# A change to a kernel

A Trainium2 kernel in raw Bass. Each change is traced through the code before it is run; then its result is given, and at the end why.

## The inputs

From the reference program:

~~~python
D_MODEL = 1024
BATCH = 1
SEQ = 1024
DEPTH = 1
N_ATT_HEADS = 8
ATT_HEAD_DIM = 128
KV_LORA = 256
IDX_HEADS = 8
IDX_DIM = 64
TOPK_MAX = 256
Q_BLOCK = 128
N_RET_HEADS = 4
RET_QK_DIM = 128
RET_V_DIM = 256
RET_CHUNK = 128
N_GROUPS = 4
EXPERTS_PER_GROUP = 4
N_EXPERTS = N_GROUPS * EXPERTS_PER_GROUP
EXPERT_FF = 256
TOP_K_EXPERTS = 2
EPS = 1e-6
ATT_Q_W = N_ATT_HEADS * ATT_HEAD_DIM
RET_QK_W = N_RET_HEADS * RET_QK_DIM
RET_V_W = N_RET_HEADS * RET_V_DIM
SPLITS = (ATT_Q_W, KV_LORA, IDX_HEADS * IDX_DIM, IDX_DIM, IDX_HEADS,
          RET_QK_W, RET_QK_W, RET_V_W, RET_V_W, D_MODEL, D_MODEL)
IN_WIDTH = sum(SPLITS)
kernel_name = "hybrid_dsa_retention_hmoe_block"
_drawn_inputs = setup_inputs
def setup_inputs(seed: int = 0) -> dict:
    key = jax.random.key(seed)
    ks = jax.random.split(key, 24)
    L = DEPTH
    f32 = jnp.float32
    def nrm(k, shape, fan_in):
        return jax.random.normal(k, shape, f32) * (fan_in ** -0.5)
    def gain(k, shape):
        return 1.0 + 0.02 * jax.random.normal(k, shape, f32)
    return {
        "x": jax.random.normal(ks[0], (BATCH, SEQ, D_MODEL), f32),
        "norm1_g": gain(ks[1], (L, D_MODEL)),
        "w_in": nrm(ks[2], (L, D_MODEL, IN_WIDTH), D_MODEL),
        "kv_norm_g": gain(ks[3], (L, KV_LORA)),
        "w_kv_up": nrm(ks[4], (L, KV_LORA, 2 * ATT_HEAD_DIM), KV_LORA),
        "q_norm_g": gain(ks[5], (L, ATT_HEAD_DIM)),
        "k_norm_g": gain(ks[6], (L, ATT_HEAD_DIM)),
        "idx_k_norm_g": gain(ks[7], (L, IDX_DIM)),
        "ret_norm_g": gain(ks[8], (L, N_RET_HEADS, RET_V_DIM)),
        "w_att_branch": nrm(ks[9], (L, ATT_Q_W, D_MODEL), ATT_Q_W),
        "w_ret_branch": nrm(ks[10], (L, RET_V_W, D_MODEL), RET_V_W),
        "w_out": nrm(ks[11], (L, D_MODEL, D_MODEL), D_MODEL),
        "norm2_g": gain(ks[12], (L, D_MODEL)),
        "w_group_router": nrm(ks[13], (L, D_MODEL, N_GROUPS), D_MODEL),
        "b_group_router": 0.01 * jax.random.normal(ks[14], (L, N_GROUPS), f32),
        "w_expert_router": nrm(ks[15], (L, D_MODEL, N_EXPERTS), D_MODEL),
        "b_expert_router": 0.01 * jax.random.normal(ks[16], (L, N_EXPERTS), f32),
        "w_exp_gate": nrm(ks[17], (L, N_EXPERTS, D_MODEL, EXPERT_FF), D_MODEL),
        "w_exp_up": nrm(ks[18], (L, N_EXPERTS, D_MODEL, EXPERT_FF), D_MODEL),
        "w_exp_down": nrm(ks[19], (L, N_EXPERTS, EXPERT_FF, D_MODEL), EXPERT_FF),
    }
def setup_inputs(seed=0):
    import zlib
    import numpy as np
    out = dict(_drawn_inputs(seed))
    spreads = {}
    factors = {'kv_norm_g': 4.135,
     'q_norm_g': 4.737,
     'k_norm_g': 7.95,
     'ret_norm_g': 21.436,
     'b_group_router': 15.638,
     'b_expert_router': 45.068,
     'norm2_g': 6.763}
    for name, (base, spread) in spreads.items():
        noise = np.random.default_rng([zlib.crc32(name.encode()), seed]).standard_normal(out[name].shape)
        drawn = base * np.exp(spread * noise) if base else spread * noise
        out[name] = __import__('jax').numpy.asarray(drawn.astype(out[name].dtype))
    for name, factor in factors.items():
        out[name] = (out[name] * factor).astype(out[name].dtype)
    return out
~~~

## The kernel

This version passes the check below. Parts that the changes do not touch are left out, as marked.

~~~python
from contextlib import ExitStack
import numpy as np
import concourse.bass as bass
from concourse import mybir
ALU = mybir.AluOpType
ACT = mybir.ActivationFunctionType
F32 = mybir.dt.float32
F32R = mybir.dt.float32r
I32 = mybir.dt.int32
U32 = mybir.dt.uint32
X = mybir.AxisListType.X
P = 128
S = 1024
D = 1024
NT = S // P
KT = D // P
HA, DH = 8, 128
KVL = 256
HI, DI = 8, 64
TOPK = 256
HR, DK, DV = 4, 128, 256
NG, EPG, NE, FF = 4, 4, 16, 256
# ... lines 23 to 25 left out
BANK = 512
# ... lines 27 to 33 left out
C_RG = C_RV + HR * DV
C_GA = C_RG + HR * DV
C_GR = C_GA + D
KVW = KVL + DI + HI
K_ID = 0
# ... lines 39 to 49 left out
NTILE = S * 2 // P + NE - 1
# ... lines 51 to 58 left out
GC = [g ** P for g in GAMMA]
# ... lines 60 to 87 left out
        self.at = {}
    def use(self, name, bank, n=1):
        before = sorted({self.released[b] for b in range(bank, bank + n)} - {None})
        self.count[bank] += 1
        for b in range(bank, bank + n):
            self.released[b] = (bank, self.count[bank])
        self.at[name] = (bank, self.count[bank], before)
    def col(self, name):
        return self.at[name][0] * BANK
    def wait_free(self, eng, name):
        for b, n in self.at[name][2]:
            eng.wait_ge(self.free[b], n)
    def wait_full(self, eng, name):
        eng.wait_ge(self.full[self.at[name][0]], self.at[name][1])
    def wait_read(self, eng, name):
        eng.wait_ge(self.free[self.at[name][0]], self.at[name][1])
    def filled(self, inst, name):
        inst.then_inc(self.full[self.at[name][0]], 1)
    def read(self, inst, name):
        inst.then_inc(self.free[self.at[name][0]], 1)
class Seq:
    def __init__(self, eng, sem):
        self.eng, self.sem, self.n = eng, sem, 0
# ... lines 111 to 120 left out
        self.n, self.half, self.parity = n, n // 2, n % 2
# ... lines 122 to 130 left out
def program(nc, w, scratch, out):
    ctx = ExitStack()
    with ctx:
        def sem(name):
            return ctx.enter_context(nc.semaphore(name))
# ... lines 136 to 146 left out
        small = sb("small", [P, 512])
# ... lines 148 to 156 left out
        NR, NH = 4, 4
# ... lines 158 to 172 left out
        def r1t(name, shape, off, dt=F32):
            return sb(name, shape, dt, at=r1 + 4 * off)
# ... lines 175 to 192 left out
        ro = r1t("ro", [P, NT, DV], 11008)
        gate = r1t("gate", [P, NT, 2 * DV], 13056)
        rT = r1t("rT", [P, S], 17408)
        rT_odd = [sb("rT_odd0", [P, BANK], at=up_at), r1t("rT_odd1", [P, BANK], 18432)]
        junk2 = r1t("junk2", [P, DV], 18432 + BANK)
# ... lines 198 to 211 stand in the diff
        sig = [r1t(f"sig{i}", [P, 4, S], i * 4096) for i in range(4)]
        a_raw = [sb(f"a_raw{i}", [P, S], at=v_at + i * 4096) for i in range(2)]
# ... lines 214 to 251 left out
        ident = cst[:, K_ID:K_ID + P]
        G1, GKV, GK, GKI, GRT, GQ = 0, 8, 10, 11, 12, 20
        S_QR = 432
        q_dram, att_dram, ret_dram = scratch["q"], scratch["att"], scratch["ret"]
        n2_dram = scratch["n2"]
# ... lines 257 to 262 left out
        s_dve, s_act, s_pool = sem("dve_seq"), sem("act_seq"), sem("pool_seq")
# ... lines 264 to 267 left out
        kT_hi_done, qT_hi_done = sem("kT_hi_done"), sem("qT_hi_done")
        q0_stored, q0_squares, q1_stored, q_squares = sem("q0_stored"), sem("q0_squares"), sem("q1_stored"), sem("q_squares")
        sT_done, state_done, ret_stored = sem("sT_done"), sem("state_done"), sem("ret_stored")
        o_mu, o_var, o_rstd, o_done = sem("o_mu"), sem("o_var"), sem("o_rstd"), sem("o_done")
# ... lines 272 to 277 stand in the diff
        mixed, mix_hi, mix_lo = sem("mixed"), sem("mix_hi"), sem("mix_lo")
# ... lines 279 to 293 left out
        def cols(src, c0, n, at=0):
            return (src, c0, n, at)
        wi = w["w_in"]
        blocks = [
            ("kv", "R", [cols(wi, C_KV, KVL, 0), cols(wi, C_KI, DI + HI, KVL)]),
            ("qi", "C", [cols(wi, C_QI, BANK)]),
        ]
        def gate_block(p):
            return (f"gate{p}", "R", [cols(wi, C_RG + p * BANK, BANK)])
        def head_block(h):
            return (f"head{h}", "H", [cols(wi, C_RQ + h * DK, DK, 0), cols(wi, C_RK + h * DK, DK, DK),
                                      cols(wi, C_RV + h * DV, DV, 2 * DK)])
        def q_block(b):
# ... lines 307 to 315 stand in the diff
        blocks += [(name, "M", [cols(w["w_out"], c * BANK, BANK)]) for name, c in (("wo0", 0), ("wo1a", 1), ("wo1b", 1))]
        OUT_TILES = {"wo0": range(NT), "wo1a": range(4), "wo1b": range(4, NT)}
        number = {name: i for i, (name, _, _) in enumerate(blocks)}
        chunks = [(i, k) for i in range(len(blocks)) for k in range(KT)]
        def pieces(c):
            i, k = chunks[c]
# ... lines 322 to 327 stand in the diff
        for c, (i, k) in enumerate(chunks):
# ... lines 329 to 337 left out
            for slot_at, _, _, _ in mine:
# ... lines 339 to 345 stand in the diff
            name, k = blocks[chunks[c][0]][0], chunks[c][1]
            return s2_kept[k] if name == "m6" else w_raw[raws[c][0][0]]
# ... lines 348 to 361 left out
        bk = Banks(full, free)
# ... lines 363 to 365 left out
        for half in range(2):
# ... lines 367 to 373 left out
        for half in range(2):
# ... lines 375 to 391 left out
        def use_phase2(h):
            for i in range(4):
                bk.use(("ro", h, i), i)
# ... lines 395 to 420 stand in the diff
            if LAG <= m < STEPS + LAG:
                for i in range((m - LAG) // HA // 4 + 1):
                    bk.use(("pT", m - LAG, i), 4 + i)
            if pv_at(m) and pv_at(m)[2] == 0:
# ... lines 425 to 431 stand in the diff
        for t in range(4):
# ... lines 433 to 448 left out
        def bank(name, n=BANK):
            c = bk.col(name)
            return ps[:, c:c + n]
        def used(c):
            if isinstance(used_at[c], int):
                return chunk_used, used_at[c]
            b, n, _ = bk.at[used_at[c]]
            return full[b], n
# ... lines 457 to 463 left out
        block = ctx.enter_context(nc.Block())
        @block.sync
        def _(sp):
            def load_chunk(c):
                for slot_at, piece, _, before in raws[c]:
                    if before >= 0:
                        sp.wait_ge(lo_ready, before + 1)
                    for src, row, c0, n, at in piece:
                        sp.dma_start(w_raw[slot_at][:, at:at + n],
                                     src[row * P:(row + 1) * P, c0:c0 + n]).then_inc(w_in[slot_at], 16)
            for t in range(NT):
                sp.dma_start(xin[:, t, :], w["x"][t * P:(t + 1) * P, :]).then_inc(x_in[t], 16)
                if t == 3:
                    sp.dma_start(cst[:], w["cst"]).then_inc(const_in, 16)
# ... lines 478 to 485 stand in the diff
                    bk.wait_full(sp, ("qT", t - 2, 1))
                    sp.dma_start(qrow[t % 2][:].rearrange("p h d -> p (h d)"),
# ... lines 488 to 500 stand in the diff
                for g in range(2):
                    bk.wait_read(sp, ("pv", t, g))
                sp.dma_start(att_dram.rearrange("(h p) s -> p h s", p=P)[:, :, t * P:(t + 1) * P],
# ... lines 504 to 510 stand in the diff
                load_chunk(number["ba0"] * KT + n)
                if n >= 2:
                    sp.wait_ge(a_lo_ready, n - 1)
                else:
                    sp.wait_ge(lo_ready, (number["m7"] + 1) * KT)
                src = att_dram if name[:2] == "ba" else ret_dram
                sp.dma_start(a_raw[n % 2][:], src[k * P:(k + 1) * P, :]).then_inc(a_in[n % 2], 16)
# ... lines 518 to 571 left out
        def _(pe):
            mm, tr = nc.tensor.matmul, nc.tensor.transpose
            def three(out, a, b, first, last, skip=False):
# ... lines 575 to 590 stand in the diff
                            bk.wait_free(pe, (name, b))
# ... lines 592 to 737 left out
            def turn(h):
                pe.wait_ge(o_done, h + 1)
                for j in range(2):
                    for half in range(2):
                        name = ("rT", h, j, half)
                        bk.wait_free(pe, name)
                        for t in range(4):
# ... lines 745 to 759 stand in the diff
                    nk = (t + 1) * P
                    name = ("lg", m)
                    bk.wait_free(pe, name)
                    if h % 4 == 0:
                        bk.wait_read(pe, ("qT", t, h // 4))
                    c = bk.col(name)
# ... lines 766 to 772 stand in the diff
                    t, h = divmod(m - LAG, HA)
                    pe.wait_ge(p_done, m - LAG + 1)
# ... lines 775 to 780 left out
                if pv_at(m):
                    t, g, part = pv_at(m)
                    name = ("pv", t, g)
                    if part == 0:
                        bk.wait_free(pe, name)
                        for i in range(t // 4 + 1):
                            bk.wait_read(pe, ("pT", HA * t + 4 * g + 3, i))
                    for kt in range(part * (t + 1) // 4, (part + 1) * (t + 1) // 4):
                        last = mm(bank(name), kvu[:, kt, DH:2 * DH], pT[:, kt, g], start=kt == 0, stop=kt == t)
                    if part == 3:
# ... lines 791 to 797 stand in the diff
                pe.wait_ge(h_gained[c], t + 1)
# ... lines 799 to 955 left out
        def _(act):
            seq = Seq(act, s_act)
            A = nc.scalar.activation
            def hi(c):
                if c >= len(chunks):
                    return
                width = width_of(c)
                if c in summed:
                    act.wait_ge(sums_done, summed.index(c) + 1)
                else:
                    act.wait_ge(w_in[raws[c][0][0]], landed[c])
                if c >= NH:
                    act.wait_ge(*used(c - NH))
                nc.scalar.copy(w_hi[c % NH][:, :width], split_from(c)[:, :width]).then_inc(hi_ready, 1)
# ... lines 970 to 1059 left out
            def out_head(h):
                if h == 2:
                    act.wait_ge(q0_stored, 16 * NT)
                for b in range(8):
# ... lines 1064 to 1069 left out
                    else:
# ... lines 1071 to 1085 stand in the diff
                for h in range(4):
                    col = S_QR + HA * t + h
                    inst = A(junk2[:, h % 2 * P:(h % 2 + 1) * P], qst0[t][:, h * DH:(h + 1) * DH], ACT.Square,
                             accum_out=small[:, col:col + 1])
                    if h == 3:
                        inst.then_inc(q0_squares, 1)
                        act.wait_ge(q0_squares, t + 1)
# ... lines 1093 to 1109 left out
            def out_phase2(h):
                if h:
                    act.wait_ge(full[7], bk.at[("rT", h - 1, 1, 1)][1])
                for i in range(4):
                    name = ("ro", h, i)
                    bk.wait_full(act, name)
                    for s in range(2):
                        c = 2 * i + s
# ... lines 1118 to 1131 stand in the diff
                    if h:
# ... lines 1133 to 1141 left out
                    if j:
                        for half in range(2):
                            act.dma_start(rows[:, half * BANK:(half + 1) * BANK], dst[half]).then_inc(ret_stored, 16)
                    else:
                        act.dma_start(rows, rT[:]).then_inc(ret_stored, 16)
            def out_block(name):
                for k in range(KT):
                    hi(number[name] * KT + k + NH - 1)
                    if name == "gate1":
# ... lines 1151 to 1170 stand in the diff
                    nk = (t + 1) * P
                    bk.wait_read(act, ("lg", m))
                    A(prob[h % 4][:, :nk], prob[h % 4][:, :nk], ACT.Exp, bias=small[:, 128 + h:129 + h],
                      scale=-1.0, accum_out=small[:, 144 + h:145 + h]).then_inc(ex_done, 1)
# ... lines 1175 to 1185 left out
                if LAG - 1 <= m < STEPS + LAG - 1:
                    t, h = divmod(m - LAG + 1, HA)
                    g = h // 4
                    for i in range(t // 4 + 1):
# ... lines 1190 to 1195 stand in the diff
                if n >= len(act_chunks):
                    return
                act.wait_ge(a_in[n % 2], 16 * (n // 2 + 1))
                if n >= 2:
                    c = number["ba0"] * KT + n - 2
                    act.wait_ge(*used(c))
                else:
                    act.wait_ge(t_lo, 16)
                nc.scalar.copy(a_hi[n % 2][:], a_raw[n % 2][:]).then_inc(a_hi_ready, 1)
            def turned_sum(n, k):
# ... lines 1206 to 1239 stand in the diff
                nc.scalar.copy(n_hi[:, f, hs], sig[2 + f // 4][:, f % 4, hs]).then_inc(mix_hi, 1)
# ... lines 1241 to 1352 left out
        def _(dve):
# ... lines 1354 to 1416 left out
            def out_phase1(h):
                for half in range(2):
                    bk.wait_read(dve, ("sc", h, half))
                V.tensor_tensor(sT[:], sT[:], cst[:, K_RM + h * P:K_RM + (h + 1) * P].unsqueeze(1).to_broadcast([P, NT, P]),
                                ALU.mult).then_inc(sT_done, 1)
                for i in range(4):
                    bk.wait_read(dve, ("kvs", h, i))
                for c in range(1, NT - 1):
                    inst = V.scalar_tensor_tensor(state[:, c, :], state[:, c - 1, :], GC[h], state[:, c, :], ALU.mult, ALU.add)
                    if c == NT - 2:
                        inst.then_inc(state_done, 1)
                    else:
                        seq(inst)
            def out_phase2(h):
                dve.wait_ge(o_rstd, h + 1)
                for c in range(NT):
                    inst = V.tensor_scalar(ro[:, c, :], ro[:, c, :], small[:, 104 + c:105 + c], small[:, 120 + c:121 + c], ALU.add, ALU.mult)
                seq(inst)
                V.tensor_tensor(ro[:], ro[:], gate[:, :, h % 2 * DV:(h % 2 + 1) * DV], ALU.mult).then_inc(o_done, 1)
# ... lines 1436 to 1444 stand in the diff
                    seq(V.max(m8, sc))
                    seq(V.match_replace(sc, m8, sc, TAKEN))
            for t in range(NT):
                nk = (t + 1) * P
                sc = dist[:, tile_off(t):tile_off(t) + nk]
                if nk <= TOPK:
                    seq(V.tensor_scalar(sc, cst[:, K_REL:K_REL + nk], float(-t * P), None, ALU.add))
# ... lines 1452 to 1478 stand in the diff
                    nk = (t + 1) * P
                    name = ("lg", m)
                    bk.wait_full(dve, name)
                    c = bk.col(name)
# ... lines 1483 to 1490 stand in the diff
                if m >= 1:
# ... lines 1492 to 1530 left out
            def build(n, k):
# ... lines 1532 to 1545 left out
                inst.then_inc(t_built, 1)
                dve.wait_ge(t_built, 4 * n + k + 1)
            def turned_lo_sum(n, k):
                q, at = ((0, 1), (0, 0), (1, 0), (0, 1))[n], f_sum[(1, 0, 0, 1)[n]]
                dve.wait_ge(t_hi, 4 * n + k + 1)
# ... lines 1551 to 1558 stand in the diff
                    out, old = {"m6": (c12, c21), "m7": (c22, c21), "m4": (c21, c21), "m5": (c22, c22), "m3": (c12, c12)}.get(name, (None, None))
# ... lines 1560 to 1584 stand in the diff
                    sr = sig[2 + f // 4][:, f % 4, hs]
                    V.tensor_tensor(sr, sr, sig[f // 4][:, f % 4, hs], ALU.add).then_inc(mixed, 1)
# ... lines 1587 to 1592 left out
            for n, (name, k) in enumerate(act_chunks):
                a_part(n + 1)
# ... lines 1595 to 1601 stand in the diff
# ... lines 1602 to 1698 left out
            NS = 2 * NT
# ... lines 1700 to 1774 left out
        def _(pool):
            seq = Seq(pool, s_pool)
            G = nc.gpsimd
# ... lines 1778 to 1786 left out
            def lo(c):
                if c >= len(chunks):
                    return
                width = width_of(c)
                pool.wait_ge(hi_ready, c + 1)
                G.tensor_tensor(w_lo[c % NH][:, :width], split_from(c)[:, :width], w_hi[c % NH][:, :width].bitcast(F32),
                                ALU.subtract).then_inc(lo_ready, 1)
# ... lines 1794 to 1808 left out
            def scale_q(t0, n):
                qr = small[:, S_QR + HA * t0:S_QR + HA * (t0 + n)]
                rstd(qr, qr, n * HA, DH)
                qr = qr.rearrange("p (t h) -> p t h", h=HA)
                pool.wait_ge(const_in, 16 * 2)
                seq(G.tensor_tensor(qr, qr, cst[:, K_SI:K_SI + HA].unsqueeze(1).to_broadcast([P, n, HA]), ALU.mult))
            def scale_rows(t):
# ... lines 1816 to 1831 stand in the diff
                G.tensor_tensor(sT[:], sT[:], cst[:, K_RM + h * P:K_RM + (h + 1) * P].unsqueeze(1).to_broadcast([P, NT, P]),
# ... lines 1833 to 1844 left out
            def means(h):
                for i in range(4):
                    bk.wait_read(pool, ("ro", h, i))
                G.tensor_scalar(small[:, 104:112], small[:, 96:104], -1.0 / DV, 0.0, ALU.mult, ALU.add).then_inc(o_mu, 1)
            def scales(h):
                pool.wait_ge(o_var, h + 1)
                rstd(small[:, 120:128], small[:, 112:120], NT, DV, (o_rstd, 1))
                pool.wait_ge(o_rstd, h + 1)
            def norm_rows(cs):
                for c in cs:
                    inst = G.tensor_scalar(ro[:, c, :], ro[:, c, :], small[:, 104 + c:105 + c], small[:, 120 + c:121 + c], ALU.add, ALU.mult)
# ... lines 1856 to 1862 stand in the diff
                    if name in norm_in:
# ... lines 1864 to 1870 left out
                    if name in states_in:
                        if k == 3:
                            mask_scores(states_in[name])
                        if k == 4:
# ... lines 1875 to 1889 stand in the diff
                gs = slice(4 * g, 4 * g + 4)
                pool.wait_ge(h_half_sq, NT)
# ... lines 1892 to 1898 stand in the diff
                if k == 3:
# ... lines 1900 to 1932 left out
def kernel(**inputs):
# ... lines 1934 to 1943 left out
    for name, (src, shape) in shapes.items():
# ... lines 1945 to 1958 left out
    scratch = {n: nc.dram_tensor(f"{n}_dram", (S, D), F32, kind=SCRATCH).ap() for n in ("q", "att", "ret", "n2")}
# ... lines 1960 to 1963 left out
~~~

## The check

Each version is built for the chip and then run in the instruction-level simulator with its race detector on. The run must end, and the outputs must be finite and agree with the reference within bounds. A version can fail by a data race, a semaphore race, a deadlock, NaN or inf, wrong values, a read of memory that it has not written, or a refusal by the build. The simulator fills memory that was never written with NaN and refuses most reads of bytes that still belong to an earlier tile.

## Change 1, to the kernel above

~~~diff
--- before.py
+++ after.py
@@ -198,14 +198,17 @@
         stmp = r1t("stmp", [P, DV], 17152)
         qst0 = [r1t(f"qst0_{t}", [P, BANK], at) for t, at in
                 enumerate([i * BANK for i in range(2)] + [3072 + i * BANK for i in range(4)] + [7168 + i * BANK for i in range(2)])]
-        qst1 = [None, None] + [r1t(f"qst1_{i}", [P, BANK], at) for i, at in
-                               enumerate((6144, 3072, 3072 + BANK, 9216, 9216 + BANK, 9216 + 2 * BANK))]
-        q_sq = [r1t(f"q_sq{i}", [P, 4, DH], 7168 + i * BANK) for i in range(2)]
+        qst1 = [None] + [r1t(f"qst1_{t + 1}", [P, BANK], at) for t, at in
+                         enumerate([2048 + i * BANK for i in range(6)] + [7680])]
+        q_sq = r1t("q_sq", [P, 4, DH], 7168)
         qrow = [r1t(f"qrow{i}", [P, HA, DH], i * D) for i in range(2)]
         qT_hi = [r1t(f"qT_hi{i}", [P, HA, P], 2048 + i * D, F32R) for i in range(2)]
         qT_lo = [[sb(f"qT_lo{2 * i + g}", [P, 4, P], F32R, at=at) for g, at in enumerate(pair)] for i, pair in enumerate(
             [(wr_at + 4 * BANK * (NR - 1), wr_at + 4 * BANK * (NR + NH - 1)),
              (wr_at + 4 * BANK * (NR + 2 * NH - 1), r1 + 4 * 18432)])]
+        qT_lo_first = [r1t(f"qT_lo_first{g}", [P, 4, P], 4096 + g * S + BANK, F32R) for g in range(2)]
+        u1_kept = r1t("u1_kept", [P, 4, BANK], 8192)
+        c11_kept = r1t("c11_kept", [P, 4, BANK], 13312)
         prob = [r1t(f"prob{i}", [P, S], 4096 + i * S) for i in range(4)]
         pT = r1t("pT", [P, NT, 2, 4 * P], 8192)
         aT = [r1t(f"aT{i}", [P, HA, P], 16384 + i * D) for i in range(2)]
@@ -272,6 +275,7 @@
         q_in, q_scaled = [sem(f"q_in{i}") for i in range(2)], sem("q_scaled")
         ex_done, p_done = sem("ex_done"), sem("p_done")
         att_stored = [sem(f"att_stored{i}") for i in range(2)]
+        u1_out, c11_out, u1_in, c11_in = (sem(n) for n in ("u1_out", "c11_out", "u1_in", "c11_in"))
         a_in = [sem(f"a_in{i}") for i in range(2)]
         sums_done, t_built, t_hi, t_lo, gates_on = (sem(n) for n in ("sums_done", "t_built", "t_hi", "t_lo", "gates_on"))
         a_hi_ready, a_lo_ready = sem("a_hi_ready"), sem("a_lo_ready")
@@ -307,9 +311,11 @@
             return (f"q{b}", "R", [cols(wi, C_Q + b * BANK, BANK)])
         blocks += [gate_block(0), head_block(0), head_block(1), q_block(0),
                    gate_block(1), head_block(2), head_block(3), q_block(1)]
-        PRODUCTS = ("m1", "m2", "m6", "m7", "m4", "m5", "m3")
+        FIRST = ("ga", "gb")
+        REST = ("m6", "m7", "m4", "m5", "m3")
+        PRODUCTS = FIRST + REST
         blocks += [(name, "P", []) for name in PRODUCTS]
-        SOURCES = {"m1": ((0, 0),), "m2": ((0, 1),), "m6": ((0, 0), (1, 0), (1, 1)), "m7": ((0, 0), (1, 0)),
+        SOURCES = {"m6": ((0, 0), (1, 0), (1, 1)), "m7": ((0, 0), (1, 0)),
                    "m4": ((1, 1),), "m5": ((0, 0),), "m3": ((0, 1),)}
         for g, src in (("ba", w["w_att"]), ("br", w["w_ret"])):
             blocks += [(f"{g}{b}", "A", [cols(src, b * BANK, BANK)]) for b in range(2)]
@@ -322,6 +328,8 @@
             name = blocks[i][0]
             if name not in PRODUCTS:
                 return [[(src, k, c0, n, at) for src, c0, n, at in blocks[i][2]]]
+            if name in FIRST:
+                return [[(wi, k, (C_GA, C_GR)[FIRST.index(name)], BANK, 0)]]
             return [[(wi, 4 * q + k % 4, (C_GA, C_GR)[k // 4] + r * BANK, BANK, 0)] for r, q in SOURCES[name]]
         raws, landed, n_in, holder = [], [], [0] * (NR + NE_RAW), [-1] * (NR + NE_RAW)
         turn_of = 0
@@ -339,7 +347,8 @@
                 holder[slot_at] = c
             raws.append(mine)
             landed.append(mine[0][2])
-        m1 = number["m1"] * KT
+        ga, gb = number["ga"] * KT, number["gb"] * KT
+        products = [("gb", 0), ("gb", 1)] + [(name, g) for name in REST for g in range(2)]
         def width_of(c):
             return sum(p[3] for p in raws[c][0][1])
         def split_from(c):
@@ -395,26 +404,31 @@
         def use_turn(h):
             for j in range(2):
                 for half in range(2):
-                    bk.use(("rT", h, j, half), 4 + 2 * j + half)
+                    bk.use(("rT", h, j, half), (0 if h == HR - 1 else 4) + 2 * j + half)
+        def use_first(name):
+            for f in range(4):
+                bk.use((name, f), 4 + f)
+            if name == "ga":
+                for g in range(2):
+                    bk.use(("qT", 0, g), 2 + g)
+            for f in range(4):
+                bk.use((name, 4 + f), 4 + f)
         ret_order = [("block", "gate0"), ("block", "head0"), ("phase1", 0), ("block", "head1"), ("phase2", 0),
                      ("phase1", 1), ("block", "q0"), ("turn", 0), ("phase2", 1), ("block", "gate1"), ("turn", 1),
                      ("block", "head2"), ("phase1", 2), ("block", "head3"), ("phase2", 2), ("phase1", 3),
-                     ("turn", 2), ("phase2", 3), ("block", "q1"), ("turn", 3)]
+                     ("block", "q1"), ("turn", 2), ("phase2", 3), ("first", "ga"), ("turn", 3)]
         for what, n in ret_order:
-            {"block": use_block, "phase1": use_phase1, "phase2": use_phase2, "turn": use_turn}[what](n)
+            {"block": use_block, "phase1": use_phase1, "phase2": use_phase2, "turn": use_turn, "first": use_first}[what](n)
         STEPS = NT * HA
         LAG = 3
         def q_turned_at(m):
             t, h = divmod(m, HA)
             at = (3, 5) if t == 0 else (1, 4)
             return (t + 1, at.index(h)) if h in at and t + 1 < NT else None
-        RET_ROUND = 23
         def pv_at(m):
             if LAG + 4 <= m < STEPS + LAG + 4:
                 (t, h) = divmod(m - LAG - 4, HA)
                 return t, h // 4, h % 4
-        for g in range(2):
-            bk.use(("qT", 0, g), 6 + g)
         for m in range(STEPS + LAG + 4):
             if m < STEPS:
                 bk.use(("lg", m), 2 * (m % 2), 2)
@@ -425,7 +439,8 @@
                 bk.use(("pv", *pv_at(m)[:2]), 6)
             if q_turned_at(m):
                 bk.use(("qT", *q_turned_at(m)), 7)
-        for name in [b[0] for b in blocks[10:number["wo0"]]]:
+        use_first("gb")
+        for name in [b[0] for b in blocks[number["m6"]:number["wo0"]]]:
             use_block(name)
         for t in range(NT):
             bk.use(("wo0", t), t)
@@ -478,8 +493,7 @@
                     sp.dma_start(gains[:, 0:NGAIN], w["gains"]).then_inc(const_in, 16)
             for j in range(2):
                 sp.dma_start(w_up[:, j, :], w["w_kv_up"][j * P:(j + 1) * P, :]).then_inc(up_in, 16)
-            first = number["m1"] * KT + NR - 1
-            for c in range(min(first, len(chunks))):
+            for c in range(ga + 4):
                 load_chunk(c)
             def load_q(t):
                 if t >= 2:
@@ -488,13 +502,24 @@
                                  q_dram[t * P:(t + 1) * P, :]).then_inc(q_in[t % 2], 16)
                     return
                 bk.wait_full(sp, ("ro", HR - 2 + t, 3))
-                sp.dma_start(qrow[t][:, 0:4].rearrange("p h d -> p (h d)"),
-                             q_dram[t * P:(t + 1) * P, 0:BANK]).then_inc(q_in[t], 16)
+                rows = qrow[t][:].rearrange("p h d -> p (h d)")[:, 0:(1 + t) * BANK]
+                sp.dma_start(rows, q_dram[t * P:(t + 1) * P, 0:(1 + t) * BANK]).then_inc(q_in[t], 16)
             sp.wait_ge(q0_stored, 16 * NT)
             load_q(0)
+            for c in range(ga + 4, ga + KT):
+                load_chunk(c)
+            sp.wait_ge(q1_stored, 16 * (NT - 1))
             load_q(1)
-            sp.wait_ge(q1_stored, 16 * (NT - 2))
+            for c in range(gb, gb + NR - 1):
+                load_chunk(c)
             load_q(2)
+            kept_rows = [n2_dram[i * 4 * P:(i + 1) * 4 * P, 0:BANK].rearrange("(f p) s -> p f s", p=P) for i in range(2)]
+            for f in range(4):
+                bk.wait_read(sp, ("ga", f))
+            sp.dma_start(kept_rows[0], u1_kept[:]).then_inc(u1_out, 16)
+            for f in range(4):
+                bk.wait_read(sp, ("ga", 4 + f))
+            sp.dma_start(kept_rows[1], c11_kept[:]).then_inc(c11_out, 16)
             for t in range(NT):
                 if t + 3 < NT:
                     load_q(t + 3)
@@ -504,7 +529,11 @@
                              aT[t % 2][:]).then_inc(att_stored[t % 2], 16)
             sp.wait_ge(att_stored[0], 16 * NT // 2)
             sp.wait_ge(att_stored[1], 16 * NT // 2)
-            for c in range(first, number["ba0"] * KT):
+            sp.wait_ge(u1_out, 16)
+            sp.dma_start(sig[1][:, :, 0:BANK], kept_rows[0]).then_inc(u1_in, 16)
+            sp.wait_ge(c11_out, 16)
+            sp.dma_start(sig[0][:, :, 0:BANK], kept_rows[1]).then_inc(c11_in, 16)
+            for c in range(gb + NR - 1, number["ba0"] * KT):
                 load_chunk(c)
             sp.wait_ge(ret_stored, 48 * HR)
             for n, (name, k) in enumerate(act_chunks):
@@ -575,16 +604,27 @@
                 mm(out, a[0], b[0], start=first, stop=False, skip_group_check=skip)
                 mm(out, a[0], b[1], start=False, stop=False, skip_group_check=skip)
                 return mm(out, a[1], b[0], start=False, stop=last, skip_group_check=skip)
+            def turn_q(t, g):
+                pe.wait_ge(q_scaled, t + 1)
+                bk.wait_free(pe, ("qT", t, g))
+                for s in range(4):
+                    last = tr(bank(("qT", t, g))[:, s * P:(s + 1) * P], qrow[t % 2][:, 4 * g + s, :], ident)
+                bk.filled(last, ("qT", t, g))
             def product(name):
                 i = number[name]
-                starts = name in ("m1", "m6", "m5")
-                q = {"m1": (0, 0), "m2": (1, 0), "m6": (0, 1), "m7": (0, 0), "m4": (1, 0), "m5": (0, 1), "m3": (1, 1)}[name]
+                starts = name in ("m6", "m5")
+                q = {"m6": (0, 1), "m7": (0, 0), "m4": (1, 0), "m5": (0, 1), "m3": (1, 1)}.get(name)
                 turns = {"m6": 0, "m7": 4, "m4": 8, "m5": 12}
                 for k in range(KT):
                     c = i * KT + k
                     pe.wait_ge(lo_ready, c + 1)
                     if name in turns and k < 4:
                         pe.wait_ge(t_lo, turns[name] + k + 1)
+                    if name in FIRST:
+                        q, starts = (k // 4, 0), k < 4
+                    if name == "ga" and k == 4:
+                        for g in range(2):
+                            turn_q(0, g)
                     for f in range(4):
                         b = 4 * (k // 4) + f
                         if k % 4 == 0:
@@ -745,15 +785,7 @@
                             last = tr(bank(name)[:, t * P:(t + 1) * P], ro[:, 4 * half + t, j * P:(j + 1) * P], ident)
                         bk.filled(last, name)
             for what, n in ret_order:
-                {"block": gemm, "phase1": phase1, "phase2": phase2, "turn": turn}[what](n)
-            def turn_q(t, g):
-                pe.wait_ge(q_scaled, t + 1)
-                bk.wait_free(pe, ("qT", t, g))
-                for s in range(4):
-                    last = tr(bank(("qT", t, g))[:, s * P:(s + 1) * P], qrow[t % 2][:, 4 * g + s, :], ident)
-                bk.filled(last, ("qT", t, g))
-            turn_q(0, 0)
-            turn_q(0, 1)
+                {"block": gemm, "phase1": phase1, "phase2": phase2, "turn": turn, "first": product}[what](n)
             for m in range(STEPS + LAG + 4):
                 if m < STEPS:
                     t, h = divmod(m, HA)
@@ -766,7 +798,7 @@
                     for k0 in range(0, nk, BANK):
                         n = min(BANK, nk - k0)
                         last = three(ps[:, c + k0:c + k0 + n].rearrange("p (t k) -> p t k", k=P),
-                                     (qT_hi[t % 2][:, h, :], qT_lo[t % 2][h // 4][:, h % 4, :]),
+                                     (qT_hi[t % 2][:, h, :], (qT_lo[t % 2] if t else qT_lo_first)[h // 4][:, h % 4, :]),
                                      (kT_hi[:, k0:k0 + n].rearrange("p (t k) -> p t k", k=P), kT_lo[:, k0 // P:(k0 + n) // P]), True, True)
                     bk.filled(last, name)
                 if LAG <= m < STEPS + LAG:
@@ -791,7 +823,7 @@
                         bk.filled(last, name)
                 if q_turned_at(m):
                     turn_q(*q_turned_at(m))
-            for name in [b[0] for b in blocks[10:number["wo0"]]]:
+            for name in [b[0] for b in blocks[number["gb"]:number["wo0"]]]:
                 gemm(name)
             def turn_h(t, c):
                 name = ("hT", t, c)
@@ -1071,15 +1103,13 @@
                         dst = rv[h % 2][:, 2 * (b - 4):2 * (b - 4) + 2, :].rearrange("p t d -> p (t d)")
                     bk.read(nc.scalar.copy(dst, bank(name)), name)
             def out_q(b):
-                if b == 1:
-                    bk.wait_full(act, ("ro", HR - 1, 3))
-                places = [qrow[t][:, 4:8].rearrange("p h d -> p (h d)") if b == 1 and t < 2 else (qst1 if b else qst0)[t][:]
+                places = [qrow[t][:, 4:8].rearrange("p h d -> p (h d)") if b == 1 and t == 0 else (qst1 if b else qst0)[t][:]
                           for t in range(NT)]
                 for t in range(NT):
                     name = (f"q{b}", t)
                     bk.wait_full(act, name)
                     bk.read(nc.scalar.copy(places[t], bank(name)), name)
-                for t in range(2 * b, NT):
+                for t in range(b, NT):
                     bk.wait_read(act, (f"q{b}", t))
                     act.dma_start(q_dram[t * P:(t + 1) * P, b * BANK:(b + 1) * BANK], places[t]).then_inc(q1_stored if b else q0_stored, 16)
             def square_q0(t):
@@ -1118,14 +1148,14 @@
                         inst = A(ro[:, c, :], bank(name)[:, s * DV:(s + 1) * DV], ACT.Identity,
                                  scale=cst[:, K_QD + h:K_QD + h + 1], accum_out=small[:, 96 + c:97 + c])
                         bk.read(inst, name) if s else seq(inst)
-            def out_stats(h):
-                act.wait_ge(o_mu, h + 1)
-                for c in range(NT):
-                    seq(A(junk2[:], ro[:, c, :], ACT.Square, bias=small[:, 104 + c:105 + c],
-                          accum_out=small[:, 112 + c:113 + c])) if c < NT - 1 else \
-                        A(junk2[:], ro[:, c, :], ACT.Square, bias=small[:, 104 + c:105 + c],
-                          accum_out=small[:, 112 + c:113 + c]).then_inc(o_var, 1)
-                act.wait_ge(o_var, h + 1)
+            def out_stats(h, rows=range(NT)):
+                if rows[0] == 0:
+                    act.wait_ge(o_mu, h + 1)
+                for c in rows:
+                    inst = A(junk2[:], ro[:, c, :], ACT.Square, bias=small[:, 104 + c:105 + c], accum_out=small[:, 112 + c:113 + c])
+                    seq(inst) if c < NT - 1 else inst.then_inc(o_var, 1)
+                if rows[-1] == NT - 1:
+                    act.wait_ge(o_var, h + 1)
             def out_turn(h):
                 for j in range(2):
                     dst = [r[:] for r in rT_odd] if j else [rT[:, 0:BANK], rT[:, BANK:]]
@@ -1151,20 +1181,34 @@
                         square_q0(k)
                 kind, i = name[:-1], int(name[-1])
                 {"gate": out_gate, "head": out_head, "q": out_q}[kind](i)
-            for what, m in ret_order:
-                {"block": out_block, "phase1": out_phase1, "phase2": out_phase2, "turn": out_turn}[what](m)
-                if what == "phase2" and m != 0:
-                    out_stats(m)
-                if (what, m) == ("phase1", 1):
-                    out_stats(0)
+                if name == "q1":
+                    hi(ga + NH - 1)
             def out_qT(t, g):
                 name = ("qT", t, g)
-                if t == 1:
-                    act.wait_ge(q1_stored, 16 * (NT - 2))
+                if t == 0:
+                    act.wait_ge(q1_stored, 16 * (NT - 1))
                 bk.wait_full(act, name)
                 nc.scalar.copy(qT_hi[t % 2][:, 4 * g:4 * g + 4, :].rearrange("p h q -> p (h q)"), bank(name)).then_inc(qT_hi_done, 1)
-            out_qT(0, 0)
-            out_qT(0, 1)
+            def out_first(name):
+                hi(ga + NH)
+                hi(ga + NH + 1)
+                out_stats(3, range(0, 4))
+                hi(ga + NH + 2)
+                for f in range(4):
+                    bk.wait_full(act, ("ga", f))
+                    bk.read(nc.scalar.copy(u1_kept[:, f], bank(("ga", f))), ("ga", f))
+                out_stats(3, range(4, NT))
+                hi(ga + KT - 1)
+                out_qT(0, 0)
+                out_qT(0, 1)
+                for c in range(gb, gb + NH - 1):
+                    hi(c)
+            for what, m in ret_order:
+                {"block": out_block, "phase1": out_phase1, "phase2": out_phase2, "turn": out_turn, "first": out_first}[what](m)
+                if what == "phase2" and m == 1:
+                    out_stats(1)
+                if what == "phase1" and m in (1, 3):
+                    out_stats(m - 1)
             for m in range(STEPS + LAG + 4):
                 if m < STEPS:
                     t, h = divmod(m, HA)
@@ -1190,6 +1234,10 @@
                         name = ("pT", m - LAG + 1, i)
                         bk.wait_full(act, name)
                         n = min(4, t + 1 - 4 * i)
+                        if m == LAG - 1:
+                            act.wait_ge(u1_out, 16)
+                        if (t, h, i) == (4, 0, 1):
+                            act.wait_ge(c11_out, 16)
                         bk.read(nc.scalar.copy(pT[:, 4 * i:4 * i + n, g, h % 4 * P:(h % 4 + 1) * P],
                                                bank(name, n * P).rearrange("p (k q) -> p k q", q=P)), name)
             def a_part(n):
@@ -1206,34 +1254,38 @@
                 q, at = ((0, 1), (0, 0), (1, 0), (0, 1))[n], f_sum[(1, 0, 0, 1)[n]]
                 act.wait_ge(t_built, 4 * (0, 0, 1, 2)[n] + k + 1)
                 if n:
-                    act.wait_ge(*used(m1 + 8 * n - 1))
+                    act.wait_ge(*used(gb + (3, 7, 15)[n - 1]))
                 nc.scalar.copy(n_hi[:, 4 * q[0] + k, q[1] * BANK:(q[1] + 1) * BANK], at[:, k]).then_inc(t_hi, 1)
-            def out_product(j, g):
-                name = PRODUCTS[j]
+            def out_product(j):
+                name, g = products[j]
                 for f in range(4):
                     nb = (name, 4 * g + f)
-                    if name == "m1":
-                        bk.wait_full(act, nb)
-                        bk.read(nc.scalar.copy(sig[2 * g + 1][:, f, 0:BANK], bank(nb)), nb)
-                    if name == "m2":
-                        bk.wait_full(act, nb)
-                        bk.read(A(sig[2 * g][:, f, 0:BANK], bank(nb), ACT.Sigmoid), nb)
+                    if j == 0:
+                        bk.wait_full(act, ("gb", f))
+                        bk.read(nc.scalar.copy(sig[3][:, f, 0:BANK], bank(("gb", f))), ("gb", f))
+                    if j == 1:
+                        bk.wait_full(act, ("gb", 4 + f))
+                        bk.read(A(sig[2][:, f, 0:BANK], bank(("gb", 4 + f)), ACT.Sigmoid), ("gb", 4 + f))
+                    if j == 2 and f == 0:
+                        act.wait_ge(c11_in, 16)
+                    if j == 2:
+                        A(sig[0][:, f, 0:BANK], sig[0][:, f, 0:BANK], ACT.Sigmoid).then_inc(gates_on, 1)
                     if name in ("m4", "m5", "m3"):
                         out = sig[2 * g + (name != "m3")][:, f, (name != "m4") * BANK:((name != "m4") + 1) * BANK]
                         bk.wait_read(act, nb)
                         A(out, out, ACT.Sigmoid).then_inc(gates_on, 1)
             for i in range(2):
                 act.wait_ge(att_stored[i], 16 * NT // 2)
-            for c in range(7 * KT):
+            for c in range(6 * KT):
                 if c >= 4 and c % 4 == 0:
-                    out_product(*divmod(c // 4 - 1, 2))
-                hi(m1 + c + NH - 1)
-                for n, first in enumerate((8, 12, 26, 33)):
+                    out_product(c // 4 - 1)
+                hi(gb + c + NH - 1)
+                for n, first in enumerate((4, 8, 18, 25)):
                     if first <= c < first + 4:
                         turned_sum(n, c - first)
-                if c == 54:
+                if c == 46:
                     a_part(0)
-            out_product(6, 1)
+            out_product(11)
             def mix_part(m):
                 act.wait_ge(mixed, m + 1)
                 f, hs = m // 2, slice(m % 2 * BANK, (m % 2 + 1) * BANK)
@@ -1436,9 +1488,11 @@
             def out_q1():
                 for t in range(NT):
                     bk.wait_read(dve, ("q1", t))
-                    src = qrow[t][:, 4:8] if t < 2 else qst1[t][:].rearrange("p (h d) -> p h d", d=DH)
-                    seq(V.tensor_tensor(q_sq[t % 2][:], src, src, ALU.mult))
-                    V.tensor_reduce(small[:, S_QR + HA * t + 4:S_QR + HA * (t + 1)], q_sq[t % 2][:], X, ALU.add).then_inc(q_squares, 1)
+                    src = qrow[t][:, 4:8] if t == 0 else qst1[t][:].rearrange("p (h d) -> p h d", d=DH)
+                    if t:
+                        dve.wait_ge(q_squares, t)
+                    seq(V.tensor_tensor(q_sq[:], src, src, ALU.mult))
+                    V.tensor_reduce(small[:, S_QR + HA * t + 4:S_QR + HA * (t + 1)], q_sq[:], X, ALU.add).then_inc(q_squares, 1)
             def take_rounds(sc, first, end):
                 for r in range(first, end):
                     m8 = small[:, 256 + r % 2 * 8:264 + r % 2 * 8]
@@ -1452,27 +1506,27 @@
                     V.tensor_tensor(sc[:, t * P:], sc[:, t * P:], cst[:, K_CAUS:K_CAUS + P], ALU.add).then_inc(dist_done, 1)
                     dve.wait_ge(dist_done, t + 1)
                     continue
-                if t == NT - 1:
-                    take_rounds(sc, 0, RET_ROUND)
-                    out_phase2(2)
-                    out_phase1(3)
-                    take_rounds(sc, RET_ROUND, TOPK // 8)
-                else:
-                    take_rounds(sc, 0, TOPK // 8)
+                take_rounds(sc, 0, TOPK // 8)
                 seq(V.tensor_scalar(sc, sc, TAKEN, -BIG, ALU.not_equal, ALU.mult))
                 V.scalar_tensor_tensor(sc, cst[:, K_REL:K_REL + nk], float(-t * P), sc, ALU.add, ALU.add).then_inc(dist_done, 1)
                 dve.wait_ge(dist_done, t + 1)
-            out_phase2(3)
             out_q1()
             def out_qT(t, g):
+                if (t, g) == (0, 0):
+                    dve.wait_ge(q1_stored, 16 * (NT - 1))
                 if (t, g) == (1, 1):
                     dve.wait_ge(ret_stored, 48 * HR)
                 dve.wait_ge(qT_hi_done, 2 * t + g + 1)
                 name = ("qT", t, g)
-                bk.read(V.tensor_tensor(qT_lo[t % 2][g][:].rearrange("p h q -> p (h q)"), bank(name),
+                bk.read(V.tensor_tensor((qT_lo[t % 2] if t else qT_lo_first)[g][:].rearrange("p h q -> p (h q)"), bank(name),
                                         qT_hi[t % 2][:, 4 * g:4 * g + 4, :].rearrange("p h q -> p (h q)").bitcast(F32), ALU.subtract), name)
             out_qT(0, 0)
             out_qT(0, 1)
+            out_phase2(3)
+            dve.wait_ge(o_done, HR)
+            for f in range(4):
+                bk.wait_full(dve, ("ga", 4 + f))
+                bk.read(V.tensor_copy(c11_kept[:, f], bank(("ga", 4 + f))), ("ga", 4 + f))
             for m in range(STEPS + 1):
                 if m < STEPS:
                     t, h = divmod(m, HA)
@@ -1483,8 +1537,6 @@
                     if m >= 4:
                         for i in range((m - 4) // HA // 4 + 1):
                             bk.wait_full(dve, ("pT", m - 4, i))
-                    if m == 2:
-                        dve.wait_ge(q1_stored, 16 * (NT - 2))
                     bk.read(V.tensor_tensor_reduce(out=prob[h % 4][:, :nk], in0=ps[:, c:c + nk], in1=dist[:, tile_off(t):tile_off(t) + nk],
                                                    scale=-(2.0 ** -(h + 1)), scalar=3e38, op0=ALU.add, op1=ALU.min,
                                                    accum_out=small[:, 128 + h:129 + h]), name)
@@ -1551,8 +1603,8 @@
                 hi_part, lo_part = n_part(*q, k)
                 sub(n_lo[:, 4 * q[0] + k, q[1] * BANK:(q[1] + 1) * BANK], at[:, k], hi_part).then_inc(t_lo, 1)
                 dve.wait_ge(t_lo, 4 * n + k + 1)
-            def out_product(j, g):
-                name = PRODUCTS[j]
+            def out_product(j):
+                name, g = products[j]
                 for f in range(4):
                     nb = (name, 4 * g + f)
                     c11, c12, c21, c22 = (sig[2 * g + r][:, f, q * BANK:(q + 1) * BANK] for r, q in ((0, 0), (0, 1), (1, 0), (1, 1)))
@@ -1560,25 +1612,29 @@
                     if out is None:
                         continue
                     bk.wait_full(dve, nb)
-                    first = {"m6": "m1", "m7": "m6", "m4": "m7", "m5": "m7", "m3": "m6"}[name]
-                    bk.wait_read(dve, (first, 4 * g + f))
+                    if name == "m6" and g == 0:
+                        dve.wait_ge(u1_in, 16)
+                    elif name == "m6":
+                        bk.wait_read(dve, ("gb", f))
+                    else:
+                        bk.wait_read(dve, ({"m7": "m6", "m4": "m7", "m5": "m7", "m3": "m6"}[name], 4 * g + f))
                     bk.read(add(out, bank(nb), old), nb)
             for i in range(2):
                 dve.wait_ge(att_stored[i], 16 * NT // 2)
-            for c in range(7 * KT):
+            for c in range(6 * KT):
                 if c >= 4 and c % 4 == 0:
-                    out_product(*divmod(c // 4 - 1, 2))
-                if c + 4 < 7 * KT:
-                    weight_sum(m1 + c + 4)
-                for n, first in enumerate((0, 24, 31)):
+                    out_product(c // 4 - 1)
+                if c + 4 < 6 * KT:
+                    weight_sum(gb + c + 4)
+                for n, first in enumerate((0, 16, 23)):
                     if first <= c < first + 4:
                         build(n, c - first)
-                for n, first in enumerate((9, 13, 27, 34)):
+                for n, first in enumerate((5, 9, 19, 26)):
                     if first <= c < first + 4:
                         turned_lo_sum(n, c - first)
-                if c == 54:
+                if c == 46:
                     a_part(0)
-            out_product(6, 1)
+            out_product(11)
             def mix(m):
                 if m < 16:
                     f, hs = m // 2, slice(m % 2 * BANK, (m % 2 + 1) * BANK)
@@ -1595,7 +1651,7 @@
                 if name == "br1":
                     mix(k)
                 if k == KT - 1:
-                    dve.wait_ge(gates_on, 24)
+                    dve.wait_ge(gates_on, 28)
                     gates = sig[int(name[-1]) + (2 if name[:2] == "br" else 0)]
                     for b in range(8):
                         g = gates[:, b // 2, b % 2 * BANK:(b % 2 + 1) * BANK]
@@ -1816,16 +1872,6 @@
                 pool.wait_ge(q_in[t % 2], 16 * (t // 2 + 1))
                 G.tensor_tensor(qrow[t % 2][:], qrow[t % 2][:], small[:, S_QR + HA * t:S_QR + HA * (t + 1)].unsqueeze(2).to_broadcast([P, HA, DH]),
                                 ALU.mult).then_inc(q_scaled, 1)
-            def out_q(b):
-                if b == 0:
-                    return
-                pool.wait_ge(q0_squares, NT)
-                for t in range(2):
-                    pool.wait_ge(q_squares, t + 1)
-                    scale_q(t, 1)
-                    scale_rows(t)
-                pool.wait_ge(q_squares, NT)
-                scale_q(2, NT - 2)
             def mask_scores(h):
                 for half in range(2):
                     bk.wait_read(pool, ("sc", h, half))
@@ -1856,7 +1902,7 @@
                 seq(inst)
             def gate_rows(h):
                 G.tensor_tensor(ro[:], ro[:], gate[:, :, h % 2 * DV:(h % 2 + 1) * DV], ALU.mult).then_inc(o_done, 1)
-            norm_in, states_in = {"q0": 0, "gate1": 1}, {"head1": 0, "q0": 1, "head3": 2}
+            norm_in, states_in = {"q0": 0, "gate1": 1, "q1": 2}, {"head1": 0, "q0": 1, "head3": 2, "q1": 3}
             def out_block(name):
                 for k in range(KT):
                     lo(number[name] * KT + k + NH - 1)
@@ -1875,15 +1921,33 @@
                             run_states(states_in[name], range(1, 4))
                         if k == 5:
                             run_states(states_in[name], range(4, NT - 1))
-                if name[0] == "q":
-                    out_q(int(name[1]))
+                if name == "q1":
+                    lo(ga + NH - 1)
+            def out_first(name):
+                pool.wait_ge(q0_squares, NT)
+                pool.wait_ge(q_squares, 1)
+                scale_q(0, 1)
+                scale_rows(0)
+                means(3)
+                lo(ga + NH)
+                lo(ga + NH + 1)
+                pool.wait_ge(q_squares, 2)
+                scale_q(1, 1)
+                lo(ga + NH + 2)
+                scales(3)
+                lo(ga + KT - 1)
+                scale_rows(1)
+                for c in range(gb, gb + NH - 1):
+                    lo(c)
+                pool.wait_ge(q_squares, NT)
+                scale_q(2, NT - 2)
             for what, m in ret_order:
                 if what == "block":
                     out_block(m)
-                if what == "phase2":
+                if what == "first":
+                    out_first(m)
+                if what == "phase2" and m < 3:
                     means(m)
-                    if m >= 2:
-                        scales(m)
             for t in range(2, NT):
                 scale_rows(t)
             def rstd2(g):
@@ -1892,7 +1956,7 @@
                 pool.wait_ge(h_sq, 4 * g + 4)
                 seq(G.tensor_tensor(small[:, 288:296][:, gs], small[:, 280:288][:, gs], small[:, 296:304][:, gs], ALU.add))
                 rstd(small[:, 288:296][:, gs], small[:, 288:296][:, gs], 4, D, (h_rstd, 1))
-            for b in blocks[10:number["wo1b"]]:
+            for b in blocks[number["gb"]:number["wo1b"]]:
                 ahead(b[0])
             for k in range(KT):
                 lo(number["wo1b"] * KT + k + NH - 1)
~~~

### Trace

Step 1. The hunks, in order.
- Layout: `qst1` moves to r1 words 2048 to 5120 (t = 1..6) and 7680 (t = 7). `q_sq` becomes one buffer at 7168. `qT_lo_first` (4608, 5632), `u1_kept` (8192 to 10240) and `c11_kept` (13312 to 15360) are new.
- Semaphores `u1_out`, `c11_out`, `u1_in`, `c11_in` are new.
- Blocks: `m1`, `m2` become `ga`, `gb`, one weight piece per chunk. `products` has 12 entries.
- Banks: turn 3 moves to 0..3; `use_first` takes 4..7 twice, with `qT` 0 in banks 2, 3 between. `ret_order` puts `q1` before `phase2` 3 and `ga` before `turn` 3.
- SP: chunks to ga+3 come early, then q loads, the rest of `ga`, three `gb` chunks, and the kept rows out to `n2_dram` and back.
- PE: `turn_q` inside `ga` at k == 4; `qT_lo_first` for t = 0.
- ACT: `out_q` loses its wait on `ro`; `out_stats` is split; `out_first` is new; products renumbered.
- DVE: one `q_sq` with a `q_squares` wait; no retention work for head 2; `c11_kept` copies; 28 for `gates_on`.
- Pool: heads 2 and 3 join `norm_in` and `states_in`; `out_first` carries q scaling, `means(3)`, `scales(3)` and the split.

Step 2. Does the chunk numbering of `hi` and `lo` stay dense? In block q1 both reach ga+2 at k = 7. `hi(ga + NH - 1)` adds ga+3. `out_first` adds ga+4, 5, 6, 7 and gb, gb+1, gb+2. The final loops start at gb+3 on both engines. Nothing is skipped or repeated.

Step 3. Bank order. PE fills (ga,0..3) in banks 4..7, then `qT` in 2 and 3, then (ga,4..7) in 4..7, then `rT` 3 in 0..3, which is the `use` order. Bank 2 for `qT` 0 waits for `ro` (3,2), read by ACT. The second half of `ga` waits on the ACT reads of (ga,f), so the partial sum is read with PE off the bank. `starts` is false for k >= 4, so (ga,4+f) accumulates onto the first half, which is the old m1 plus m2. The values hold.

Step 4. Can `out_first` deadlock? Pool needs `q_squares` 1 (DVE), then `q_in[0]` (SP, after `ro` (2,3)), then `means(3)` (ACT reads of `ro`), and only then lo(ga+4). ACT meanwhile needs used(ga), which needs only lo(ga). ACT waits `o_mu` 4, given by Pool before lo(ga+4). (ga,f) full needs lo(ga+3), issued by Pool at the end of q1. `scales(3)` waits `o_var` 4, given by ACT's second statistics half, which does not depend on lo(ga+7). No cycle is found.

Step 5. Head 2 on Pool: stats(2) follow phase1 3 on ACT, and the `norm_in` entry for q1 is 2, the same shape as head 0 with q0. `o_done` 4 on DVE: PE's turn 2 needs `o_done` 3, and head 3's `ro` follows that turn through `full[7]`, so Pool's three increments precede the fourth. Closed.

Step 6. Kept buffers. `u1_kept` is written after (ga,f) is full, and PE runs `phase2` 3 before `ga`, so PE reads there are over. `c11_kept` lies inside `gate` (13056 to 17152); `dve.wait_ge(o_done, HR)` closes it. `pT` starts at 8192 and overlaps `u1_kept` in kt 0 and 1, closed by `act.wait_ge(u1_out, 16)` at m == LAG - 1. Word 13312 is kt = 5; the wait on `c11_out` at t = 4 comes earlier. The return loads follow `att_stored`.

Step 7. `qT_lo_first` at 4608 to 5120 and 5632 to 6144 lies in the upper halves of `prob0` and `prob1`. For t < 4, nk is at most 512, so the upper half stays untouched until t = 4. The write over `qst1_6` follows `q1_stored` 112 (seven stores of 16), and DVE's own square reads of it are covered by `dve.wait_ge(q_squares, t)` at t = 7. Closed.

Step 8. `qT_hi[0]` is words 2048 to 3072, which is now `qst1_1` (2048 to 2560) and `qst1_2` (2560 to 3072). Who else reads those bytes? Two readers: the ACT-issued stores, and DVE's `out_q1`: `seq(V.tensor_tensor(q_sq[:], src, src, ALU.mult))` with src = `qst1[t]` at t = 1 and 2. The writer is ACT: `nc.scalar.copy(qT_hi[t % 2][:, 4 * g:4 * g + 4, :]...)` in `out_qT(0, 0)` and `out_qT(0, 1)`. The stores are closed by `act.wait_ge(q1_stored, 16 * (NT - 1))`. Does anything order the DVE reads before the copy?

Step 9. Follow the chain back. The copy waits for `qT` (0,0) full. PE's `turn_q(0, 0)` waits `q_scaled` 1, after `lo_ready` ga+5 at k = 4. `q_scaled` 1 is Pool's `scale_rows(0)`, after `pool.wait_ge(q_squares, 1)`. That value is given by DVE's reduce of t = 0, before it reads `qst1_1`. lo(ga+4), which gives `lo_ready` ga+5, precedes `pool.wait_ge(q_squares, 2)` in Pool's stream.

ACT's own earlier waits: hi(ga+4..ga+7) need used(ga..ga+3) and landed weights, whose slots by a four-slot turn need lo of at most ga+3; the slot assignment itself is left out. `o_mu` 4 comes from `means(3)`, before `q_squares` 2. `o_var` is ACT's own. `q1_stored` counts DMAs that wait only on ACT's reads of the banks. None passes through `q_squares` 2 or 3.

Step 10. Could the old layout's protection remain? Before the change `scale_q` and `scale_rows` also started after `q_squares` 1, but `qst1` held nothing in 2048 to 3072: its places were 6144, 3072, 3584 and 9216 on. The overlap is new. DVE's own `q1_stored` wait in its `out_qT` is after `out_q1` and orders nothing for ACT. The overview skill page states that engines run in parallel and meet only through semaphores, so the DVE reads and the ACT writes are unordered. By time DVE usually wins, since its t = 1 product follows within a short span while Pool, PE and ACT pass the chain; a numeric fault is unlikely, but the ordering is missing.

Step 11. The rest. `turned_sum` waits gb+3, gb+7 and gb+15, the last uses of (0,0), (1,0) and (0,1). The loops run c = 4..44 for j = 0..10 and then 11. `gates_on` is 4 + 24 = 28. `q_sq` reuse is held by `dve.wait_ge(q_squares, t)`. Whether 2048 to 3072 is free of head 3's data during block q1 rests on lines left out.

Step 12. Weighing. One fault stands on printed lines: ACT's `qT_hi[0]` copies against DVE's reads of `qst1[1]` and `qst1[2]`, with only `q_squares` 1 in the chain. No deadlock or wrong operand was found ahead of it. The forecast is that the race detector reports these bytes; the doubt is an unseen wait or a slot assignment that brings in a later Pool step.

Verdict before the run: it fails with a data race (chance of passing: 24 in 100).

### Result

The version failed with a data race.

~~~text
RaceCondition: Single-core race (core 0)
WRITE(qT_hi0_126) without proper synchronization with prior op READ(qst1_1_116) which is DVE instruction #502, but this WRITE is only synchronized with DVE instructions through #501.
Prior Instruction I-14847 : DVE TensorTensor wait:S[q_squares]>=1 out=[dt.float32@q_sq_123_set:[[512, 128], [1, 512]]] in=[dt.float32@qst1_1_116_set:[[512, 128], [1, 512]], dt.float32@qst1_1_116_set:[[512, 128], [1, 512]]] op=AluOpType.mult  update:S[dve_seq]++1
Current Instruction I-12059 : ACT TensorCopy wait:S[bank_full2]>=35 out=[dt.float32r@qT_hi0_126_set:[[1024, 128], [1, 512]]] in=[dt.float32@ps_set+1024:[[4096, 128], [1, 512]]]  update:S[qT_hi_done]++1
~~~

## Trying a fix

Steps 8 and 9 found this: ACT's `qT_hi0_126` write waits only for `bank_full2` at 35, a chain that carries DVE through #501, `q_squares` 1, and misses #502, the t = 1 product reading `qst1_1_116`. The g = 1 copy has the same gap over `qst1[2]`; `q_squares` 3 on ACT covers both.

~~~diff
--- before.py
+++ after.py
@@ -1188,4 +1188,5 @@
                 if t == 0:
                     act.wait_ge(q1_stored, 16 * (NT - 1))
+                    act.wait_ge(q_squares, 3)
                 bk.wait_full(act, name)
                 nc.scalar.copy(qT_hi[t % 2][:, 4 * g:4 * g + 4, :].rearrange("p h q -> p (h q)"), bank(name)).then_inc(qT_hi_done, 1)
~~~

The third `q_squares` increment comes from the reduce of t = 2, behind both products that read `qst1[1]` and `qst1[2]`, so both copies are ordered. The later increments follow the counted ones through DVE's own waits. `out_q1` needs nothing that ACT issues after this point, so no cycle arises. The remaining risk is a second fault behind the first, in the moved buffers or the renumbered products, whose surroundings are partly left out. Chance of passing: 77 in 100.

The patched version passed the check.

The run confirms that the added wait removes the reported race and that nothing behind it fails; the patched version was not run on a chip. The wait cures the fault. The body of `Seq`, which orders each product before its reduce, and part of DVE's stream before `out_q1` are left out; the pass speaks for both in the simulator only. For the g = 0 copy a count of 2 would do, so its overlap with the t = 2 work is given up. "waits only for `bank_full2`" leaves out `act.wait_ge(q1_stored, 16 * (NT - 1))`, which covers the stores, not DVE's reads.

## Why change 1 failed

The deciding rule, from the Trainium skill's architecture overview, is that engines run in parallel and meet only through semaphores, so a writer needs waits, its own or through a chain, that reach every reader of the old bytes. Before the change no wait was needed here: separate addresses protected these reads, since `qst1` had no place under `qT_hi[0]`. On a chip the hazard is real, since nothing orders the reads before the write; whether the values would come out wrong was not run.

The trace in hindsight. Steps 8 and 9 decided it: they name the buffers, the writer, the reader and the last DVE event in the chain.

The failing run settles step 9's doubt about slot assignment and step 12's about an unseen wait: neither brought in a later DVE event. It also confirms that the build and the run reached this point. The pass of the patched version supports steps 2 to 7 in the simulator.

Step 11 left the words 2048 to 3072 during block q1 to unseen lines; the pass speaks for them in the simulator. Step 10's claim that DVE usually wins is a timing guess, not run. The trace named no second fault, and the patched run showed none.

To carry over. When a staging buffer is moved under a buffer that another engine fills, list every reader of the old data, compute reads as well as DMA stores, and check that the writer's waits reach every one of them. A chain that starts at the first of several increments covers only the first trip.
